# A change to a kernel

A Trainium2 kernel in raw Bass. Each change is traced through the code before it is run; then its result is given, and at the end why.

## The inputs

From the reference program:

~~~python
D_MODEL = 1024
BATCH = 1
SEQ = 256
DEPTH = 2
N_MIXERS = 4
N_PER_MIXER = tuple((DEPTH - m + N_MIXERS - 1) // N_MIXERS for m in range(N_MIXERS))
PLE_DIM = 256
ROPE_THETA = 10000.0
EPS = 1e-6
Q_BLOCK = 128
D_FF = (-((-8 * D_MODEL) // 3) + 255) // 256 * 256
GLA_HEADS = 4
GLA_DK = D_MODEL // 2
GLA_DV = D_MODEL
GLA_HK = GLA_DK // GLA_HEADS
GLA_HV = GLA_DV // GLA_HEADS
GLA_RANK = 16
GLA_TAU = 16.0
GLA_CHUNK = 64
GLA_IN = 2 * GLA_DK + 2 * GLA_DV + 2 * GLA_RANK
DIFF_HEAD_DIM = 64
DIFF_HEADS = D_MODEL // (2 * DIFF_HEAD_DIM)
DIFF_IN = 3 * D_MODEL
SSD_D_INNER = 2 * D_MODEL
SSD_HEAD_DIM = 64
SSD_HEADS = SSD_D_INNER // SSD_HEAD_DIM
SSD_GROUPS = 8
SSD_STATE = 128
SSD_CONV = 5
SSD_CHUNK = 128
SSD_CONV_DIM = SSD_D_INNER + 2 * SSD_GROUPS * SSD_STATE
SSD_IN = SSD_D_INNER + SSD_CONV_DIM + 2 * SSD_HEADS
DIL_PAIRS = ((128, 1), (512, 4), (2048, 16))
DIL_GROUPS = len(DIL_PAIRS)
DIL_HEADS = 16
DIL_HEAD_DIM = 64
DIL_WIDTH = DIL_HEADS * DIL_HEAD_DIM
def setup_inputs(seed=0):
    out = dict(first_inputs(seed))
    for name, value in second_inputs(seed + 1).items():
        if name != "x":
            out[name + "_2"] = value
    return out
def setup_inputs(seed=0):
    import zlib
    import numpy as np
    out = dict(_drawn_inputs(seed))
    spreads = {}
    factors = {'ple_norm': 4.369,
     'gla_b_gate_f': 8.0,
     'gla_b_gate_b': 8.0,
     'diff_lam_q1': 4.683,
     'diff_lam_k1': 6.922,
     'diff_lam_q2': 3.745,
     'diff_lam_k2': 6.36,
     'norm_g_2': 4.069,
     'q_norm_g_2': 8.0,
     'k_norm_g_2': 8.0}
    for name, (base, spread) in spreads.items():
        noise = np.random.default_rng([zlib.crc32(name.encode()), seed]).standard_normal(out[name].shape)
        drawn = base * np.exp(spread * noise) if base else spread * noise
        out[name] = jnp.asarray(drawn.astype(out[name].dtype))
    for name, factor in factors.items():
        out[name] = (out[name] * factor).astype(out[name].dtype)
    return out
~~~

## The kernel

This version passes the check below. Parts that the changes do not touch are left out, as marked.

~~~python
import math
from contextlib import ExitStack
import numpy as np
import concourse.bass as bass
from concourse import mybir
from concourse.alu_op_type import AluOpType as ALU
F32 = mybir.dt.float32
F32R = mybir.dt.float32r
U32 = mybir.dt.uint32
ACT = mybir.ActivationFunctionType
AXX = mybir.AxisListType.X
P = 128
SEQ, D = 256, 1024
TT = SEQ // P
KT = D // P
NW = 512
EPS = 1e-6
FF = (-((-8 * D) // 3) + 255) // 256 * 256
# ... lines 19 to 21 left out
HALF = D // 2
GLA_H, GLA_HK, GLA_HV, GLA_C, GLA_R = 4, 128, 256, 64, 16
GLA_K = GLA_H * GLA_HK
DF_H, DF_HD = 8, 64
LAMBDA_INIT = 0.8 - 0.6 * math.exp(-0.3)
MB_H, MB_HD = 16, 64
CONV_K = 3
IN, OUT = KT // 2, [KT // 4] * 4
# ... lines 30 to 42 left out
CV_OUT = CV_IN + 8
# ... lines 44 to 47 left out
for _n in TILES:
    END.append(END[-1] + _n)
UNITS = END[-1]
Z_COLS = 2 * GLA_R * KT
RAW, RING = 4, 8
AHEAD = 6
def plan(first, tiles, steps, ends_first=False):
    base = END[first]
    found = [(base + u, 1, n, step, arg) for u, row in steps.items() for n, (step, arg) in enumerate(row)]
    found += [(END[first + t + 1], 0 if ends_first else 2, 0, "tile", t) for t in range(tiles)]
    return [(u, step, arg) for u, _, _, step, arg in sorted(found, key=lambda x: x[:3])]
GLA_PLAN = plan(GLA_IN, 7, {
    3: [("zT", 0)], 5: [("gates", 0)], 6: [("expabs", 0)], 7: [("ln", 0)], 10: [("qkT", 0)],
    11: [("cumulate", 0)], 12: [("cumulate", 1)], 14: [("kDT", 0)], 15: [("kDT", 1), ("scores", 0)],
    16: [("scores", 1)], 17: [("states", 0)], 19: [("states", 1), ("out", 0)], 20: [("y", 0)],
    21: [("out", 1)], 22: [("states", 2), ("y", 1)], 23: [("states", 3)], 24: [("half", 0), ("out", 2)],
    25: [("out", 3)], 26: [("y", 2), ("y", 3)], 28: [("half", 1)]}, ends_first=True)
_steps = {1: [("second", 0)], 21: [("av", 0), ("av", 1), ("osq", 0), ("av", 2), ("av", 3), ("osq", 1)],
          22: [("osums", 0)], 23: [("norm", 0), ("pair", 0)],
          24: [("pair", 1)], 25: [("av", 4), ("av", 5), ("osq", 2)], 26: [("av", 6), ("av", 7), ("osq", 3)]}
for _h, _u in enumerate((14, 16, 17, 18, 20, 21, 22, 23)):
    for _step, _at in (("scores", _u), ("soft", _u + 1), ("aT", _u + 2)):
        _steps.setdefault(_at, []).append((_step, _h))
for _n, _u in enumerate(((6, 5, 6, 8, 9), (8, 10, 12, 13, 14), (13, 15, 16, 17, 18), (18, 17, 18, 19, 20))):
    for _step, _at in zip((("sums", _n), ("rope", _n), ("add", _n), ("qkT", 2 * _n), ("qkT", 2 * _n + 1)), _u):
        _steps.setdefault(_at, []).append(_step)
for _u, _step in ((22, ("osums", 1)), (23, ("norm", 1)), (26, ("osums", 2)),
                  (27, ("norm", 2)), (27, ("osums", 3)), (27, ("pair", 2)), (28, ("norm", 3)), (28, ("pair", 3))):
# ... lines 76 to 91 stand in the diff
K_ID, K_TRI, K_MASK, K_COS, K_SIN, K_DIST, N_CONST = 0, 128, 384, 640, 768, 896, 896 + 384
R_GQ, R_GK, R_LAM, N_ROWS = 0, 128, 256, 512
T_BANKS = (4, 5, 6, 7)
class Count:
    def __init__(self, sem):
        self.sem, self.value, self.turn, self.rate = sem, {}, None, {}
    def up(self, name, by=1):
        self.value[name] = self.value.get(name, 0) + by
        return self.value[name]
    def wait(self, eng, name, value):
        if self.turn is not None:
            eng.wait_ge(self.sem(name), self.turn * self.rate[name] + value)
# ... lines 104 to 106 left out
        self.turn, self.rate, self.before = turn, rate, dict(self.value)
# ... lines 108 to 113 left out
def build(nc, stream, x, p, cols_d, rows_d, consts_d, wgate_d, out):
    ctx = ExitStack()
    with ctx:
        def sb(name, shape, dt=F32, scope=ctx):
            return scope.enter_context(nc.sbuf_tensor(name, shape, dt))
        sems = {}
        def sem(name):
            if name not in sems:
                sems[name] = ctx.enter_context(nc.semaphore(name))
            return sems[name]
        bank = [ctx.enter_context(nc.psum_tensor(f"bank{b}", [P, NW], F32)) for b in range(8)]
        raw = sb("raw", [P, RAW, 2 * NW])
        whi = sb("whi", [P, RING, 2 * NW], F32R)
        wlo = sb("wlo", [P, RING, 2 * NW], F32R)
        h = sb("h", [P, TT, D])
        X = (sb("x_hi", [P, KT, SEQ], F32R), sb("x_lo", [P, KT, SEQ], F32R))
        Y = (sb("y_hi", [P, KT, SEQ], F32R), sb("y_lo", [P, KT, SEQ], F32R))
# ... lines 131 to 135 left out
        junk = sb("junk", [P, NW])
# ... lines 137 to 142 left out
        ident = consts[:, K_ID:K_ID + P]
# ... lines 144 to 148 left out
        qkT = sb("gla_qkT", [P, 2, GLA_H * SEQ], scope=s)
        qE = sb("gla_qE", [P, 2, GLA_H * SEQ], scope=s)
        kE = sb("gla_kE", [P, 2, GLA_H * SEQ], scope=s)
        gv = sb("gla_v", [P, TT, D], scope=s)
        gr = sb("gla_r", [P, TT, D], scope=s)
        gtmp = sb("gla_tmp", [P, 4, NW], scope=s)
        wg = sb("gla_wgate", [33, 2 * GLA_K], scope=s)
        zT = sb("gla_zT", [33, SEQ], scope=s)
# ... lines 157 to 161 left out
        probs = qkT[:, 0, :].rearrange("p (t n) -> p t n", t=TT)
# ... lines 163 to 172 left out
        sig = sb("ple_gate", [P, TT, NW], scope=s)
        gated = sb("ple_gated", [P, TT, NW], scope=s)
        s.close()
        s = phase()
        dtok = sb("df_tok", [P, 2, TT, NW], scope=s)
        dsq = sb("df_sq", [P, TT, NW], scope=s)
        dp = sb("df_p", [P, 2, 2, TT, SEQ], scope=s)
        daT = sb("df_aT", [P, 4, NW], scope=s)
        dm2 = sb("df_m2", [P, TT, NW], scope=s)
        dT = sb("df_qkT", [P, 2, DF_H, SEQ], scope=s)
        dv = sb("df_v", [P, TT, D], scope=s)
        do = sb("df_o", [P, TT, D], scope=s)
# ... lines 185 to 187 left out
        dstat = sb("df_stat", [P, DF_H, 16], scope=s)
        lam = sb("df_lam", [P, 8], scope=s)
        s.close()
        s = phase()
        cact = sb("cv_act", [P, 2, TT, 2, P], scope=s)
        cprod = sb("cv_prod", [P, 2, TT, 2, P], scope=s)
        cu = sb("cv_u", [P, 2, SEQ + CONV_K - 1], scope=s)
        cc = sb("cv_c", [P, 4, SEQ], scope=s)
        s.close()
        s = phase()
        mtok = sb("mb_tok", [P, 2, TT, NW], scope=s)
        msq = sb("mb_sq", [P, TT, NW], scope=s)
# ... lines 200 to 209 stand in the diff
        msum = sb("mb_sum", [P, TT, MB_H], scope=s)
        mrec = sb("mb_rec", [P, TT, MB_H], scope=s)
        s.close()
        O_BANK = (4, 4, 4, 7)
        GLA_Y_BANKS = (((5, 6), 0), ((7, 4), 4))
        DF_Y_BANK = (7, 7, 4, 5)
        def gla_gain(kt):
            return cols[:, C_GLA + kt % 2:C_GLA + kt % 2 + 1]
        block = ctx.enter_context(nc.Block())
        def layer(n):
            return (FFN_IN0, FFN_OUT0, PLE0) if n == 0 else (FFN_IN1, FFN_OUT1, PLE1)
        @block.sync
        def _(sp):
            for n in range(4):
                at = slice(n * SEQ, (n + 1) * SEQ)
                sp.dma_start(h[:, :, at], x.rearrange("(t p) d -> p t d", p=P)[:, :, at]).then_inc(sem(f"x_in{n}"), 16)
                if n == 0:
                    sp.dma_start(ident, consts_d[:, K_ID:K_ID + P]).then_inc(sem("ident_in"), 16)
# ... lines 228 to 234 left out
            sp.dma_start(rows[:, :], rows_d.to_broadcast([P, N_ROWS])).then_inc(sem("rows_in"), 16)
# ... lines 236 to 249 left out
        def _(pool):
# ... lines 251 to 257 left out
            def row_norm(j):
                pool.wait_ge(sem("stats"), 4 * (j + 1))
                step(nc.gpsimd.tensor_tensor(ms[:, j, 0, :], stats[:, j, 0, :], stats[:, j, 1, :], ALU.add))
                power(ms[:, j, 0, :], ms[:, j, 1, :], rstd[:, j, :], TT, 1.0 / D).then_inc(sem("rstd"), 1)
# ... lines 262 to 267 left out
            for hd in range(GLA_H):
                pool.wait_ge(sem("gla_sq"), TT * (hd + 1))
                both = slice(hd, TT * GLA_H, GLA_H)
# ... lines 271 to 279 left out
            def df_cos(m):
                for k in range(TT):
                    xt = dtok[:, m % 2, k, :].rearrange("p (a e) -> p a e", a=4)
                    pool.wait_ge(sem("df_swap"), TT * m + k + 1)
                    cos = rot[:, (0, 1, 1, 0)[m], 0, k, :].unsqueeze(1).to_broadcast([P, 4, P])
# ... lines 285 to 299 left out
            for _, what, arg in DF_PLAN:
                if what == "sums":
# ... lines 302 to 308 left out
            for t in range(4):
                pool.wait_ge(sem("mb_ss"), TT * (t + 1))
                power(mss[:, 0, :], mss[:, 1, :], mss[:, 2, :], TT * 8, 1.0 / MB_HD).then_inc(sem("mb_rstd"), 1)
        @block.scalar
        def _(act):
            c = Count(sem)
            pos = [0]
            A = nc.scalar.activation
            def split_to(end):
                for u in range(pos[0], min(end, UNITS)):
# ... lines 319 to 322 left out
                    A(whi[:, u % RING, 0:w], raw[:, u % RAW, 0:w], ACT.Copy).then_inc(sem("w_hi"), 1)
                pos[0] = max(pos[0], min(end, UNITS))
            def lhs_hi(dst, gain, banks, kt0=None):
                kt0 = 2 * (banks[0] - T_BANKS[0]) if kt0 is None else kt0
                for n, b in enumerate(banks):
                    c.wait(act, "lhs_filled", c.up("lhs_filled"))
                    kt = kt0 + 2 * n
                    for k in range(2):
                        scale = 1.0 if gain is None else gain(kt + k)
                        last = A(dst[0][:, kt + k, :], bank[b][:, k * SEQ:(k + 1) * SEQ], ACT.Copy, scale=scale)
                    last.then_inc(sem("lhs_hi"), 1)
# ... lines 334 to 385 left out
            for u, step, arg in GLA_PLAN:
# ... lines 387 to 389 left out
                elif step == "expabs":
                    for g in range(4):
                        act.wait_ge(sem("gla_abs"), g + 1)
                        A(gtmp[:, g, :], gtmp[:, g, :], ACT.Exp).then_inc(sem("gla_expabs"), 1)
                elif step == "ln":
                    for g in range(4):
                        act.wait_ge(sem("gla_expabs"), g + 1)
                        A(gtmp[:, g, :], gtmp[:, g, :], ACT.Ln, bias=1.0).then_inc(sem("gla_ln"), 1)
# ... lines 398 to 411 left out
                elif step == "kDT":
                    for g in (2 * arg, 2 * arg + 1):
                        act.wait_ge(sem("gla_kDt_filled"), g + 1)
                        A(kDt[:, arg, g % 2, :], bank[T_BANKS[g]][:, :], ACT.Copy).then_inc(sem("gla_kDt"), 1)
# ... lines 416 to 476 left out
            def df_tile(t):
# ... lines 478 to 486 left out
                for k in range(TT):
                    A(dsq[:, k, :], dtok[:, t % 2, k, :], ACT.Square).then_inc(sem("df_sq"), 1)
            def df_qkT(n):
                act.wait_ge(sem("df_T_filled"), n + 1)
                hd = 4 * (n // 4) + 2 * (n % 2)
                A(dT[:, (0, 1, 1, 0)[n // 2], hd:hd + 2, :], bank[7][:, :].rearrange("p (a s) -> p a s", a=2),
                  ACT.Copy).then_inc(sem("df_T"), 1)
            def df_exp(hd):
                if hd >= 2:
                    act.wait_ge(sem("df_aT_filled"), hd - 1)
                for m in range(2):
                    act.wait_ge(sem("df_max"), 4 * hd + 2 * (m + 1))
                    for q in range(TT):
                        col = q * 8 + 2 * (hd % 4) + m
                        A(dp[:, hd % 2, m, q, :], bank[4 + m][:, q * SEQ:(q + 1) * SEQ], ACT.Exp,
                          scale=dqr[:, hd // 4, col:col + 1], bias=dstat[:, hd, 4 + 2 * m + q:5 + 2 * m + q],
                          accum_out=dstat[:, hd, 8 + 2 * m + q:9 + 2 * m + q]).then_inc(sem("df_exp"), 1)
            def df_copy(hd):
# ... lines 505 to 507 left out
                A(daT[:, hd % 4, :], bank[6][:, :], ACT.Copy).then_inc(sem("df_aT"), 1)
            def df_out(hd):
                act.wait_ge(sem("df_av"), hd + 1)
                A(do[:, :, (hd - 1) * P:(hd + 1) * P], bank[7 - hd // 2 % 2][:, :].rearrange("p (q n) -> p q n", q=TT),
                  ACT.Copy).then_inc(sem("df_o"), 1)
            def df_osq(n):
# ... lines 514 to 517 left out
                A(dsq[:, :, n % 2 * SEQ:(n % 2 + 1) * SEQ], do[:, :, n * SEQ:(n + 1) * SEQ], ACT.Square)\
                    .then_inc(sem("df_osq"), 1)
            act.wait_ge(sem("df_lam"), 2)
            A(lam[:, 2:4], lam[:, 0:2], ACT.Exp).then_inc(sem("df_lamexp"), 1)
            for u, step, arg in DF_PLAN:
# ... lines 523 to 525 left out
                elif step == "qkT":
                    df_qkT(arg)
                elif step == "scores":
# ... lines 529 to 531 left out
                elif step == "av" and arg % 2 == 1:
# ... lines 533 to 535 left out
                elif step == "pair":
                    lhs_hi(X, lambda kt: cols[:, C_DF:C_DF + 1], (DF_Y_BANK[arg],), 2 * arg)
            ffn(1, Y)
            def conv_tile(t):
                split_to(END[t + 1] + AHEAD)
                c.wait(act, "w_used", END[t + 1])
                for k in range(TT):
                    A(cact[:, (t - CV_IN) % 2, k, 0, :], bank[2 * (t % 2) + k][:, 2 * P:3 * P], ACT.Copy,
                      scale=rstd[:, 6, k:k + 1])
                    A(cact[:, (t - CV_IN) % 2, k, 1, :], bank[2 * (t % 2) + k][:, 3 * P:4 * P], ACT.Silu,
# ... lines 546 to 558 left out
            def mb_tile(t):
                m = MB_QK.index(t) if t in MB_QK else None
                if m is not None:
                    if m >= 2:
                        act.wait_ge(sem("mb_T_filled"), 2 * (m - 1))
                    evacuate(MB_IN + t, 7, lambda k: mtok[:, m % 2, k, :], NW, "mb_in")
                    if m:
                        act.wait_ge(sem("mb_ss"), TT * m)
                    act.wait_ge(sem("mb_in"), TT * (t + 1))
                    for k in range(TT):
                        A(msq[:, k, :], mtok[:, m % 2, k, :], ACT.Square).then_inc(sem("mb_sq"), 1)
                elif t < 6:
                    evacuate(MB_IN + t, 7, lambda k: mv[:, k, t // 3 * NW:(t // 3 + 1) * NW], NW, "mb_in")
                else:
                    evacuate(MB_IN + t, 7, lambda k: mz[:, k, (t - 6) * NW:(t - 5) * NW], NW, "mb_in",
                             func=ACT.Silu)
            def mb_qkT(m):
                for b in range(2):
                    act.wait_ge(sem("mb_T_filled"), 2 * m + b + 1)
                    blk = 4 * (m // 2) + 2 * b
                    A(mT[:, m % 2, blk:blk + 2, :], bank[4 + b][:, :].rearrange("p (a s) -> p a s", a=2),
                      ACT.Copy, scale=mgain[:, m % 2:m % 2 + 1]).then_inc(sem("mb_T"), 1)
            def mb_exp(hd):
                act.wait_ge(sem("mb_max"), hd + 1)
                if hd >= 4:
                    act.wait_ge(sem("mb_pT_filled"), hd - 3)
                for q in range(TT):
                    lo, hi = (0, P) if q == 0 else (P, 3 * P)
                    A(mp[:, hd % 4, lo:hi], ms2[:, hd % 2, lo:hi], ACT.Exp, bias=mstat[:, hd % 2, 2 + q:3 + q],
# ... lines 588 to 596 stand in the diff
                if step == "tile":
                    mb_tile(arg)
                elif step == "qkT":
                    mb_qkT(arg)
                elif step == "exp":
# ... lines 602 to 609 stand in the diff
            c = Count(sem)
            pos = [0]
            V = nc.vector
            def split_to(end):
                for u in range(pos[0], min(end, UNITS)):
                    c.wait(dve, "w_hi", u + 1)
                    w = Z_COLS if u == 0 else 2 * NW
                    V.tensor_tensor(wlo[:, u % RING, 0:w], raw[:, u % RAW, 0:w],
                                    whi[:, u % RING, 0:w].bitcast(F32), ALU.subtract).then_inc(sem("w_lo"), 1)
                pos[0] = max(pos[0], min(end, UNITS))
            def lhs_lo(dst, gain, banks, kt0=None):
                kt0 = 2 * (banks[0] - T_BANKS[0]) if kt0 is None else kt0
                for n, b in enumerate(banks):
                    c.wait(dve, "lhs_hi", c.up("lhs_hi"))
                    kt = kt0 + 2 * n
                    if gain is None:
                        V.tensor_tensor(dst[1][:, kt:kt + 2, :], bank[b][:, :].rearrange("p (k s) -> p k s", k=2),
                                        dst[0][:, kt:kt + 2, :].bitcast(F32), ALU.subtract)\
                            .then_inc(sem("lhs"), 1)
                        continue
                    for k in range(2):
                        last = V.scalar_tensor_tensor(dst[1][:, kt + k, :], bank[b][:, k * SEQ:(k + 1) * SEQ],
                                                      gain(kt + k), dst[0][:, kt + k, :].bitcast(F32),
                                                      ALU.mult, ALU.subtract)
                    last.then_inc(sem("lhs"), 1)
            def norm_gain(j):
                return lambda kt: cols[:, C_NORM + j * KT + kt:C_NORM + j * KT + kt + 1]
# ... lines 637 to 642 left out
            def mixer_out(tile, j, dst):
                residual(tile, 0)
                split_to(END[tile + 1] + 2 + AHEAD)
                lhs_lo(dst, norm_gain(j), (4, 5))
                residual(tile + 1, 1)
                split_to(END[tile + 2] + 1 + AHEAD)
                lhs_lo(dst, norm_gain(j), (6, 7))
            def parts_out(out, j, dst):
                residual(out + 2, 0)
                split_to(END[out + 4] - 1 + AHEAD)
                lhs_lo(dst, norm_gain(j), (4, 5))
                residual(out + 3, 1)
                split_to(END[out + 4] + 1 + AHEAD)
                lhs_lo(dst, norm_gain(j), (6, 7))
            V.memset(zT[32:33, :], 1.0).then_inc(sem("gla_ones"), 1)
            split_to(1)
            dve.wait_ge(sem("cols_in"), 16)
            lhs_lo(X, norm_gain(0), (4, 5, 6, 7))
            split_to(4)
            def gla_grown(d):
                dve.wait_ge(sem("gla_qkT"), 4)
                dve.wait_ge(sem("gla_exp"), 4 * (d + 1))
                V.tensor_tensor(qE[:, d, :], qkT[:, 0, :], grown[:, 0, :], ALU.mult).then_inc(sem("gla_gated"), 1)
                V.tensor_tensor(kE[:, d, :], qkT[:, 1, :], grown[:, 1, :], ALU.mult).then_inc(sem("gla_gated"), 1)
# ... lines 667 to 670 left out
                V.tensor_tensor(kD[:, d, :].rearrange("p (a i) -> p a i", i=GLA_C),
                                kE[:, d, :].rearrange("p (a i) -> p a i", i=GLA_C),
                                decay[:, d, :].unsqueeze(2).to_broadcast([P, GLA_H * 4, GLA_C]), ALU.mult)\
                    .then_inc(sem("gla_gated"), 1)
            def gla_probs(d):
# ... lines 676 to 680 left out
                for t in range(TT):
# ... lines 682 to 685 left out
                    mask = consts[:, K_MASK + d * P:K_MASK + (d + 1) * P].bitcast(U32).unsqueeze(1)\
                        .to_broadcast([P, GLA_H, P])
# ... lines 688 to 712 left out
            def gla_y(hd):
                dve.wait_ge(sem("gla_rstd"), hd + 1)
                dve.wait_ge(sem("gla_in"), 8 + 4 * (hd // 2))
                for t in range(TT):
                    at = slice(hd * GLA_HV, (hd + 1) * GLA_HV)
# ... lines 718 to 720 left out
            for u, step, arg in GLA_PLAN:
                split_to(u + AHEAD if u > END[GLA_IN + 1] + 2 else u + 1)
                if step == "zT":
# ... lines 724 to 731 left out
                    V.tensor_copy(zT[0:32, :], bank[0][0:32, 0:SEQ]).then_inc(sem("gla_z"), 1)
# ... lines 733 to 747 left out
                elif step == "ln":
                    for g in range(4):
                        at = slice((g // 2) * GLA_K, (g // 2 + 1) * GLA_K)
# ... lines 751 to 764 left out
            def ffn(n, src):
# ... lines 766 to 774 left out
                def parts(t, kt, at):
# ... lines 776 to 782 left out
                    V.tensor_tensor(M[1][:, bass.ds(kt, 2), :], src_ap, M[0][:, bass.ds(kt, 2), :].bitcast(F32),
                                    ALU.subtract).then_inc(sem("ffn_lhs"), 1)
# ... lines 785 to 803 left out
                V.tensor_tensor(PT[1][:, :, :], bank[6][:, :].rearrange("p (k s) -> p k s", k=2),
                                PT[0][:, :, :].bitcast(F32), ALU.subtract).then_inc(sem("pT"), 1)
# ... lines 806 to 879 left out
            def df_lambda():
                dve.wait_ge(sem("df_lamexp"), 1)
                V.tensor_tensor(lam[:, 4:5], lam[:, 3:4], lam[:, 2:3], ALU.subtract).then_inc(sem("df_lam"), 1)
                dve.wait_ge(sem("df_lam"), 3)
                V.tensor_scalar(lam[:, 5:6], lam[:, 4:5], LAMBDA_INIT, None, ALU.subtract).then_inc(sem("df_lam"), 1)
# ... lines 885 to 916 left out
            def df_y(n):
# ... lines 918 to 920 left out
                V.tensor_tensor(o4, o4, f4.unsqueeze(3).to_broadcast([P, TT, 2, P]), ALU.mult)\
# ... lines 922 to 924 left out
            for u, step, arg in DF_PLAN:
                split_to(u + AHEAD)
                if step == "sums":
# ... lines 928 to 932 left out
                elif step == "scores":
# ... lines 934 to 940 left out
                elif step == "pair":
                    lhs_lo(X, lambda kt: cols[:, C_DF:C_DF + 1], (DF_Y_BANK[arg],), 2 * arg)
            parts_out(DF_OUT, 4, Y)
            ffn(1, Y)
# ... lines 945 to 954 left out
            def conv_parts(t, blk, at):
                par = (t - CV_IN) % 2
                b = T_BANKS[par]
                split_to(at + AHEAD)
                c.wait(dve, "cv_T_filled", c.up("cv_T_filled"))
                def tap(k):
                    return cols[:, bass.ds(blk * CONV_K + (C_CONV + k), 1)]
# ... lines 962 to 971 left out
                step(V.tensor_scalar(Y[0][:, bass.ds(blk, 1), :], cc[:, 3, :].unsqueeze(1), 1.0, None, ALU.mult))
                V.tensor_tensor(Y[1][:, bass.ds(blk, 1), :], cc[:, 3, :].unsqueeze(1),
                                Y[0][:, bass.ds(blk, 1), :].bitcast(F32), ALU.subtract).then_inc(sem("cv_lhs"), 1)
# ... lines 975 to 991 left out
            V.tensor_scalar(mgain[:, 0:1], cols[:, C_QG:C_QG + 1], MB_HD ** -0.5, None, ALU.mult)
            V.tensor_copy(mgain[:, 1:2], cols[:, C_KG:C_KG + 1]).then_inc(sem("mb_gain"), 1)
            def mb_max(hd):
                slope = 2.0 ** (-8.0 * (hd + 1) / MB_H)
                dve.wait_ge(sem("mb_scores"), hd + 1)
                if hd >= 2:
                    dve.wait_ge(sem("mb_exp"), TT * (hd - 1))
                V.scalar_tensor_tensor(ms2[:, hd % 2, 0:3 * P], consts[:, K_DIST:K_DIST + 3 * P], slope,
                                       bank[4 + hd % 2][:, 0:3 * P], ALU.mult, ALU.add)\
                    .then_inc(sem("mb_biased"), 1)
                dve.wait_ge(sem("mb_biased"), hd + 1)
                V.tensor_reduce(mstat[:, hd % 2, 0:1], ms2[:, hd % 2, 0:P], AXX, ALU.max)
                V.tensor_reduce(mstat[:, hd % 2, 1:2], ms2[:, hd % 2, P:3 * P], AXX, ALU.max)\
                    .then_inc(sem("mb_rowmax"), 1)
# ... lines 1006 to 1026 stand in the diff
                    head_sums(arg, msq, mss, "mb_sq", "mb_ss", "mb_rstd")
# ... lines 1028 to 1040 stand in the diff
                dve.wait_ge(sem("last"), t + 1)
                V.tensor_tensor(h[:, t, HALF:], h[:, t, HALF:], bank[2 * ((MB_OUT + 3) % 2) + t][:, :], ALU.add)\
                    .then_inc(sem("h_new"), 1)
        @block.tensor
        def _(pe):
            c = Count(sem)
            T = nc.tensor
            free = {}
            def claim(b):
                if b in free:
                    c.wait(pe, *free[b])
            def product(tile, lhs, signal, kt0=0, need=None, hooks=(), beside=None, part=None):
# ... lines 1053 to 1055 left out
                for k in range(n):
# ... lines 1057 to 1060 left out
                    if k == 0 and part != 1:
                        claim(pair)
                        claim(pair + 1)
# ... lines 1064 to 1067 left out
                    for t in range(TT):
                        for kk in range(2):
                            kt = kt0 + 2 * k + kk
                            for i, (a, w) in enumerate(((0, whi), (0, wlo), (1, whi))):
                                last = T.matmul(bank[pair + t][:, :],
                                                lhs[a][:, kt, t * P:(t + 1) * P],
                                                w[:, u % RING, kk * NW:(kk + 1) * NW],
# ... lines 1075 to 1077 left out
                            last.then_inc(sem("last"), 1)
                    if u != UNITS - 1:
                        last.then_inc(sem("w_used"), 1)
                if signal is not None:
                    for t in range(TT):
                        free[pair + t] = (signal, c.up(signal))
            def lhs_T(src, banks, kt0=None):
                need = []
                kt0 = 2 * (banks[0] - T_BANKS[0]) if kt0 is None else kt0
                for n, b in enumerate(banks):
                    claim(b)
                    for k in range(2):
                        for t in range(TT):
                            kt = kt0 + 2 * n + k
                            last = T.transpose(bank[b][:, k * SEQ + t * P:k * SEQ + (t + 1) * P],
                                               src[:, t, kt * P:(kt + 1) * P], ident)
                    last.then_inc(sem("lhs_filled"), 1)
                    free[b] = ("lhs", c.up("lhs"))
                    need.append(free[b])
                return need
            def h_T(half, version):
                pe.wait_ge(sem("h_new"), 4 * (version - 1) + 2 * (half + 1))
                return lhs_T(h, (4, 5) if half == 0 else (6, 7))
            def parts(tile, lhs, need, beside, version=None):
                got = []
                for part in range(2):
                    for t in range(2):
                        hooks = [(1, lambda: got.extend(h_T(0, version)))] if version and part == t == 1 else ()
                        product(tile + 2 * part + t, lhs, "h_new" if part else None, kt0=4 * part, part=part,
                                need=need if t == 0 else None, beside=beside, hooks=hooks)
                return got
            def chained(tile, lhs, signal, version, need=None, hooks=()):
                got = []
                product(tile, lhs, signal, need=need, hooks=hooks)
                product(tile + 1, lhs, signal, hooks=[(2, lambda: got.extend(h_T(0, version)))])
                return got
            pe.wait_ge(sem("ident_in"), 16)
            need = []
            for n in range(4):
                pe.wait_ge(sem(f"x_in{n}"), 16)
                need += lhs_T(h, (T_BANKS[n],))
            def z_product():
                pe.wait_ge(sem("w_lo"), 1)
                for kt in range(KT):
                    c.wait(pe, *need[kt // 2])
                    for i, (a, w) in enumerate(((0, whi), (0, wlo), (1, whi))):
                        last = T.matmul(bank[0][0:2 * GLA_R, 0:SEQ], w[:, 0, kt * 2 * GLA_R:(kt + 1) * 2 * GLA_R],
                                        X[a][:, kt, :], start=kt == i == 0, stop=kt == KT - 1 and i == 2)
                last.then_inc(sem("w_used"), 1)
                free[0] = ("gla_zT", 1)
            def z_factors():
                pe.wait_ge(sem("gla_diag"), 3)
                claim(4)
                for t in range(TT):
                    last = T.matmul(bank[4][0:2 * GLA_R, t * P:(t + 1) * P], gtmp[:, 2, 0:2 * GLA_R],
                                    gtmp[:, t, 0:P], start=True, stop=True)
                last.then_inc(sem("gla_factors"), 1)
                free[4] = ("gla_zT", 1)
# ... lines 1136 to 1179 left out
            def gla_scores(d):
                for t in range(TT):
                    g = 2 * d + t
                    claim(T_BANKS[g])
                    for hd in range(GLA_H):
                        at = slice(hd * SEQ + t * P, hd * SEQ + (t + 1) * P)
# ... lines 1186 to 1208 left out
            def gla_o(hd):
# ... lines 1210 to 1214 left out
                for t in range(TT):
                    at = slice(t * GLA_HV, (t + 1) * GLA_HV)
# ... lines 1217 to 1220 left out
                    for n, (ch, d) in enumerate(inter):
                        r = (ch % 2) * GLA_C
                        last = T.matmul(bank[b][r:r + GLA_C, at],
                                        qE[:, d, hd * SEQ + ch * GLA_C:hd * SEQ + (ch + 1) * GLA_C],
                                        st[:, ch - 1 if d == 0 else 5 - ch, :], start=False, stop=True,
                                        skip_group_check=True)
# ... lines 1227 to 1255 left out
            got = parts(GLA_OUT, Y, gla_halves, gla_beside, 1)
            def ffn(n, src, got):
# ... lines 1258 to 1294 left out
                half0 = []
# ... lines 1296 to 1309 left out
            def df_T(n):
# ... lines 1311 to 1313 left out
                for k in range(2):
                    for tt in range(TT):
                        last = T.transpose(bank[7][:, k * SEQ + tt * P:k * SEQ + (tt + 1) * P],
                                           dtok[:, t % 2, tt, (2 * b + k) * P:(2 * b + k + 1) * P], ident)
                last.then_inc(sem("df_T_filled"), 1)
                free[7] = ("df_T", n + 1)
            def df_scores(hd):
                if hd % 2 == 0:
                    pe.wait_ge(sem("df_T"), (3, 4, 7, 8)[hd // 2])
                claim(4)
                claim(5)
                for q in range(TT):
                    for m in range(2):
                        r = slice(m * DF_HD, (m + 1) * DF_HD)
                        last = T.matmul(bank[4 + m][:, q * SEQ:(q + 1) * SEQ], dT[r, 0, hd, q * P:(q + 1) * P],
                                        dT[r, 1, hd, :], start=True, stop=True)
                        if q == TT - 1:
                            last.then_inc(sem("df_scores"), 1)
                            free[4 + m] = ("df_exp", 4 * hd + 2 * (m + 1))
            def df_aT(hd):
                pe.wait_ge(sem("df_a"), TT * (hd + 1))
                claim(6)
                for k in range(TT):
                    for q in range(TT):
                        last = T.transpose(bank[6][:, k * SEQ + q * P:k * SEQ + (q + 1) * P],
                                           dp[:, hd % 2, 0, q, k * P:(k + 1) * P], ident)
                last.then_inc(sem("df_aT_filled"), 1)
                free[6] = ("df_aT", hd + 1)
            def df_av(hd):
# ... lines 1343 to 1346 left out
                if hd % 2 == 0:
                    claim(b)
                for q in range(TT):
                    for k in range(TT):
                        last = T.matmul(bank[b][:, q * SEQ + (hd % 2) * P:q * SEQ + (hd % 2 + 1) * P],
# ... lines 1352 to 1354 left out
                if hd % 2 == 1:
                    free[b] = ("df_o", hd // 2 + 1)
            df_half0, df_pairs = list(half) + [None, None], [None] * 4
            def df_beside(u):
                for at, step, arg in DF_PLAN:
                    if at != u:
                        continue
                    if step == "second":
                        df_half0[2:4] = h_T(1, 3)
                    elif step == "qkT":
                        df_T(arg)
                    elif step == "scores":
# ... lines 1367 to 1369 left out
                    elif step == "av":
                        df_av(arg)
                    elif step == "pair":
                        pe.wait_ge(sem("df_y"), arg + 1)
                        df_pairs[arg:arg + 1] = lhs_T(do, (DF_Y_BANK[arg],), 2 * arg)
            product(DF_IN, Y, "df_in", need=df_half0, beside=df_beside)
            for t in range(1, 6):
                product(DF_IN + t, Y, "df_in", beside=df_beside)
            half = ffn(1, Y, parts(DF_OUT, X, df_pairs, df_beside, 4))
            def cv_T(t):
                b = T_BANKS[(t - CV_IN) % 2]
                c.wait(pe, "cv_prod", TT * (t - CV_IN + 1))
                claim(b)
                for m in range(2):
                    for tt in range(TT):
                        last = T.transpose(bank[b][:, m * SEQ + tt * P:m * SEQ + (tt + 1) * P],
                                           cprod[:, (t - CV_IN) % 2, tt, m, :], ident)
                last.then_inc(sem("cv_T_filled"), 1)
                free[b] = ("cv_lhs", c.up("cv_lhs"))
            more3 = list(half) + [None, None]
# ... lines 1390 to 1399 left out
            for b, (name, value) in list(free.items()):
                free[b] = (name, value + {"cv_prod": 4, "cv_lhs": 2}.get(name, 0))
            product(CV_IN + 7, X, "cv_prod", hooks=[(2, lambda: cv_T(CV_IN + 6))])
            got = chained(CV_OUT, Y, "h_new", 7, need=[("cv_lhs", 2 * (k + 1)) for k in range(4)],
                          hooks=[(2, lambda: cv_T(CV_IN + 7))])
            def mb_T(m):
                pe.wait_ge(sem("mb_unit"), TT * (m + 1))
                for b in range(2):
                    claim(4 + b)
                    for k in range(2):
                        for tt in range(TT):
                            last = T.transpose(bank[4 + b][:, k * SEQ + tt * P:k * SEQ + (tt + 1) * P],
# ... lines 1412 to 1427 stand in the diff
                for n in range(3):
# ... lines 1429 to 1450 stand in the diff
                        continue
                    if step == "second":
                        half0[2:4] = h_T(1, 7)
                    elif step == "qkT":
                        mb_T(arg)
                    elif step == "scores":
                        mb_scores(arg)
                    elif step == "pT":
# ... lines 1459 to 1467 stand in the diff
            parts(MB_OUT, Y, halves, mb_beside)
def _units(w, tiles):
    k = w.shape[0]
    return np.concatenate([w[:, t].reshape(k // 256, 2, P, NW).transpose(0, 2, 1, 3).reshape(k // 256, P, 2 * NW)
                           for t in tiles])
def _plain(n):
    return [slice(t, t + NW) for t in range(0, n, NW)]
def _ordered(width, *tiles):
    return [slice(t * width, (t + 1) * width) for t in tiles]
def _parts(w):
    return np.concatenate([_units(w[k:k + HALF], _plain(D)) for k in (0, HALF)])
def _grouped(n, parts, of):
# ... lines 1480 to 1488 left out
    half = DF_HD // 2
# ... lines 1490 to 1498 left out
def kernel(**inputs):
# ... lines 1500 to 1503 left out
    z = gla[:, 3 * D:3 * D + 2 * GLA_R].reshape(KT, P, 2 * GLA_R).transpose(1, 0, 2).reshape(P, -1)
    first = np.zeros((1, P, 2 * NW), np.float32)
    first[0, :, :z.shape[1]] = z
    def layer(n):
        gate, proj = _units(a["ple_w_gate"][n], _plain(D)), _units(a["ple_w_proj"][n], _plain(D))
        return [_units(a["ffn_w_in"][n], _grouped(2 * FF, 2, 256)), _units(a["ffn_w_out"][n], _plain(D)),
                gate[:KT // 2], proj[:1], gate[KT // 2:], proj[1:]]
    stream = np.concatenate(
        [first, _units(gla, _ordered(NW, 0, 1, 2, 4, 3, 5)), _parts(a["gla_w_out"][0])] + layer(0)
        + [_units(a["diff_w_in"][0], _ordered(NW, 0, 2, 3, 1, 4, 5)), _parts(a["diff_w_out"][0])] + layer(1)
        + [_units(a["conv_w_in_2"][0], _grouped(4 * D, 4, P)), _units(a["conv_w_out_2"][0], _plain(D)),
           _units(a["attn_w_in_2"][0], _ordered(NW, 0, 2, 4, 1, 3, 5, 6, 7)), _parts(a["attn_w_out_2"][0])])
    norms = [a["norm_mix"][0], a["norm_ffn"][0], a["ple_norm"][0], a["norm_mix"][1], a["norm_ffn"][1],
             a["ple_norm"][1], a["norm_g_2"][0], a["norm_g_2"][1]]
    cols = np.concatenate(
        [g.reshape(-1, P).T for g in norms + [a["gla_g_out"][0], a["diff_g_sub"][0]]]
        + [np.concatenate([a[g][0]] * 2)[:, None] for g in ("q_norm_g_2", "k_norm_g_2")]
        + [a["conv_w_2"][0].reshape(CONV_K, KT, P).transpose(2, 1, 0).reshape(P, -1)], 1)
# ... lines 1522 to 1531 left out
    out = nc.dram_tensor("out", (SEQ, D), F32, kind="ExternalOutput").ap()
# ... lines 1533 to 1535 left out
    return r.results[0]["out"].reshape(1, SEQ, D)
~~~

## The check

Each version is built for the chip and then run in the instruction-level simulator with its race detector on. The run must end, and the outputs must be finite and agree with the reference within bounds. A version can fail by a data race, a semaphore race, a deadlock, NaN or inf, wrong values, a read of memory that it has not written, or a refusal by the build. The simulator fills memory that was never written with NaN and refuses most reads of bytes that still belong to an earlier tile.

## Change 1, to the kernel above

~~~diff
--- before.py
+++ after.py
@@ -76,16 +76,16 @@
     _steps.setdefault(_u, []).append(_step)
 DF_PLAN = plan(DF_IN, 6, _steps, ends_first=True)
 MB_QK = (0, 1, 3, 4)
-_steps = {1: [("second", 0)], 12: [("qkT", 1)]}
-for _h in range(MB_H):
-    _u = 12 + _h if _h < 8 else 16 + _h
-    _pT = _u + (3 if _h < 14 else 2)
-    for _step, _at in (("scores", _u), ("exp", _u + 1), ("pT", _pT), ("av", _pT + (2 if _h < 14 else 1))):
-        _steps.setdefault(_at, []).append((_step, _h))
-for _n, _u in enumerate(((4, 6, 8), (8, 10), (17, 19, 20), (20, 22, 23))):
-    for _step, _at in zip(("sums", "unit", "qkT"), _u):
-        _steps.setdefault(_at, []).append((_step, _n))
-for _u, _step in ((29, ("z", 0)), (31, ("half", 0)), (34, ("z", 1)), (35, ("half", 1))):
+MB_PAIRS, MB_GROUPS = MB_H // 2, MB_H // 4
+_steps = {1: [("second", 0)], 4: [("sums", 0)], 6: [("unit", 0)], 8: [("qkT", 0), ("sums", 1)], 10: [("unit", 1)],
+          11: [("qkT", 1)], 17: [("sums", 2)], 19: [("unit", 2)], 20: [("qkT", 2), ("sums", 3)], 22: [("unit", 3)],
+          23: [("qkT", 3)], 31: [("zT", 0)]}
+for _i, _u in enumerate((13, 15, 17, 19, 24, 26, 28, 30)):
+    for _step, _at, _arg in (("scores", _u, _i), ("exp", _u + 1, 2 * _i), ("exp", _u + 1, 2 * _i + 1),
+                             ("pT", _u + 2, 2 * _i), ("pT", _u + 3, 2 * _i + 1), ("av", _u + 4, _i)):
+        _steps.setdefault(_at, []).append((_step, _arg))
+for _u, _step in ((28, ("zn", 0)), (29, ("zn", 1)), (30, ("zn", 2)), (32, ("zn", 3)), (31, ("zT", 1)), (32, ("zT", 2)),
+                  (33, ("zT", 3)), (31, ("y", 0)), (31, ("y", 1)), (34, ("y", 2)), (35, ("y", 3))):
     _steps.setdefault(_u, []).append(_step)
 MB_PLAN = plan(MB_IN, 8, _steps)
 C_NORM, C_GLA, C_DF, C_QG, C_KG, C_CONV, N_COLS = 0, 64, 66, 67, 68, 69, 69 + KT * CONV_K
@@ -200,10 +200,10 @@
         mT = sb("mb_qkT", [P, 2, KT, SEQ], scope=s)
         mv = sb("mb_v", [P, TT, D], scope=s)
         mz = sb("mb_z", [P, TT, D], scope=s)
-        mo = sb("mb_o", [P, TT, D], scope=s)
+        moT = sb("mb_oT", [P, KT, SEQ], scope=s)
         ms2 = sb("mb_s", [P, 2, 3 * P], scope=s)
         mp = sb("mb_p", [P, 4, 3 * P], scope=s)
-        mpT = sb("mb_pT", [P, 3, 3 * P], scope=s)
+        mpT = sb("mb_pT", [P, 4, 3 * P], scope=s)
         mgain = sb("mb_gain", [P, 2], scope=s)
         mss = sb("mb_ss", [P, 3, TT * 8], scope=s)
         mstat = sb("mb_stat", [P, 2, 4], scope=s)
@@ -588,9 +588,21 @@
                       accum_out=msum[:, q, hd:hd + 1]).then_inc(sem("mb_exp"), 1)
             def mb_copy(hd):
                 act.wait_ge(sem("mb_pT_filled"), hd + 1)
-                if hd >= 3:
-                    act.wait_ge(sem("mb_av"), hd - 2)
-                A(mpT[:, hd % 3, :], bank[6][:, 0:3 * P], ACT.Copy).then_inc(sem("mb_pT"), 1)
+                if hd >= 4:
+                    act.wait_ge(sem("mb_av"), hd // 2 - 1)
+                A(mpT[:, hd % 4, :], bank[6][:, 0:3 * P], ACT.Copy).then_inc(sem("mb_pT"), 1)
+            def mb_oT(g):
+                act.wait_ge(sem("mb_av"), 2 * (g + 1))
+                A(moT[:, 2 * g:2 * g + 2, :], bank[7][:, :].rearrange("p (k s) -> p k s", k=2), ACT.Copy)\
+                    .then_inc(sem("mb_oT"), 1)
+            def mb_zT_last():
+                act.wait_ge(sem("mb_zT_filled"), MB_GROUPS)
+                act.wait_ge(sem("mb_ss"), TT * 4)
+                A(msq[:, 0, :], bank[5][:, :], ACT.Copy).then_inc(sem("mb_zT"), 1)
+            def mb_yhi(g):
+                for k in (2 * g, 2 * g + 1):
+                    act.wait_ge(sem("mb_y"), k + 1)
+                    A(Y[0][:, k, :], moT[:, k, :], ACT.Copy).then_inc(sem("mb_yhi"), 1)
             act.wait_ge(sem("mb_gain"), 1)
             for u, step, arg in MB_PLAN:
                 split_to(u + AHEAD + 1)
@@ -602,8 +614,12 @@
                     mb_exp(arg)
                 elif step == "pT":
                     mb_copy(arg)
-                elif step == "half":
-                    lhs_hi(Y, None, (4, 5) if arg == 0 else (6, 7))
+                elif step == "av" and arg % 2 == 1 and arg < MB_PAIRS - 1:
+                    mb_oT(arg // 2)
+                elif step == "zT" and arg == MB_GROUPS - 1:
+                    mb_zT_last()
+                elif step == "y":
+                    mb_yhi(arg)
             split_to(UNITS)
         @block.vector
         def _(dve):
@@ -1006,21 +1022,31 @@
                 dve.wait_ge(sem("mb_rowmax"), hd + 1)
                 V.tensor_scalar(mstat[:, hd % 2, 2:4], mstat[:, hd % 2, 0:2], -1.0, None, ALU.mult)\
                     .then_inc(sem("mb_max"), 1)
-            def mb_o(hd):
-                g = hd // 4
-                dve.wait_ge(sem("mb_exp"), TT * (hd + 1))
+            def mb_zn(g):
+                dve.wait_ge(sem("mb_exp"), TT * 4 * (g + 1))
                 V.reciprocal(mrec[:, :, 4 * g:4 * g + 4], msum[:, :, 4 * g:4 * g + 4]).then_inc(sem("mb_recip"), 1)
                 dve.wait_ge(sem("mb_recip"), g + 1)
-                dve.wait_ge(sem("mb_av"), hd + 1)
-                V.tensor_tensor(mo[:, :, g * SEQ:(g + 1) * SEQ].rearrange("p q (a e) -> p q a e", a=4),
-                                bank[7][:, :].rearrange("p (q a e) -> p q a e", q=TT, a=4),
-                                mrec[:, :, 4 * g:4 * g + 4].unsqueeze(3).to_broadcast([P, TT, 4, MB_HD]), ALU.mult)\
-                    .then_inc(sem("mb_o"), 1)
+                dve.wait_ge(sem("mb_in"), TT * (7 + g // 2))
+                z4 = mz[:, :, g * SEQ:(g + 1) * SEQ].rearrange("p q (a e) -> p q a e", a=4)
+                V.tensor_tensor(z4, z4, mrec[:, :, 4 * g:4 * g + 4].unsqueeze(3).to_broadcast([P, TT, 4, MB_HD]),
+                                ALU.mult).then_inc(sem("mb_zn"), 1)
             def mb_y(g):
-                dve.wait_ge(sem("mb_o"), 2 * (g + 1))
-                dve.wait_ge(sem("mb_in"), TT * (7 + g))
-                V.tensor_tensor(mz[:, :, g * NW:(g + 1) * NW], mz[:, :, g * NW:(g + 1) * NW],
-                                mo[:, :, g * NW:(g + 1) * NW], ALU.mult).then_inc(sem("mb_y"), 1)
+                dve.wait_ge(sem("mb_zT_filled"), g + 1)
+                if g < MB_GROUPS - 1:
+                    dve.wait_ge(sem("mb_oT"), g + 1)
+                else:
+                    dve.wait_ge(sem("mb_av"), MB_PAIRS)
+                    dve.wait_ge(sem("mb_zT"), 1)
+                for k in range(2):
+                    at = slice(k * SEQ, (k + 1) * SEQ)
+                    oT, zT_ = (moT[:, 2 * g + k, :], bank[4 + g % 2][:, at]) if g < MB_GROUPS - 1 \
+                        else (bank[7][:, at], msq[:, 0, at])
+                    V.tensor_tensor(moT[:, 2 * g + k, :], oT, zT_, ALU.mult).then_inc(sem("mb_y"), 1)
+            def mb_ylo(g):
+                for k in (2 * g, 2 * g + 1):
+                    dve.wait_ge(sem("mb_yhi"), k + 1)
+                    V.tensor_tensor(Y[1][:, k, :], moT[:, k, :], Y[0][:, k, :].bitcast(F32), ALU.subtract)\
+                        .then_inc(sem("mb_lhs"), 1)
             for u, step, arg in MB_PLAN:
                 split_to(u + AHEAD)
                 if step == "sums":
@@ -1028,13 +1054,13 @@
                 elif step == "unit":
                     head_unit(arg, mtok, mss, "mb_rstd", "mb_unit")
                 elif step == "scores":
-                    mb_max(arg)
-                elif step == "av" and arg % 4 == 3:
-                    mb_o(arg)
-                elif step == "z":
+                    mb_max(2 * arg)
+                    mb_max(2 * arg + 1)
+                elif step == "zn":
+                    mb_zn(arg)
+                elif step == "y":
                     mb_y(arg)
-                elif step == "half":
-                    lhs_lo(Y, None, (4, 5) if arg == 0 else (6, 7))
+                    mb_ylo(arg)
             split_to(UNITS)
             residual(MB_OUT + 2, 0)
             for t in range(TT):
@@ -1412,16 +1438,19 @@
                                                mtok[:, m % 2, tt, (2 * b + k) * P:(2 * b + k + 1) * P], ident)
                     last.then_inc(sem("mb_T_filled"), 1)
                     free[4 + b] = ("mb_T", 2 * m + b + 1)
-            def mb_scores(hd):
-                b = 4 + hd % 2
-                if hd % 8 == 0:
-                    pe.wait_ge(sem("mb_T"), 4 * (hd // 8 + 1))
-                claim(b)
-                r, blk = slice((hd % 2) * MB_HD, (hd % 2 + 1) * MB_HD), hd // 2
-                T.matmul(bank[b][:, 0:P], mT[r, 0, blk, 0:P], mT[r, 1, blk, 0:P], start=True, stop=True)
-                T.matmul(bank[b][:, P:3 * P], mT[r, 0, blk, P:SEQ], mT[r, 1, blk, :], start=True, stop=True)\
-                    .then_inc(sem("mb_scores"), 1)
-                free[b] = ("mb_biased", hd + 1)
+            def mb_scores(i):
+                if i % 4 == 0:
+                    pe.wait_ge(sem("mb_T"), 4 * (i // 4 + 1))
+                for m in range(2):
+                    claim(4 + m)
+                for q in range(TT):
+                    for m in range(2):
+                        r = slice(m * MB_HD, (m + 1) * MB_HD)
+                        last = T.matmul(bank[4 + m][:, (0, P)[q]:(P, 3 * P)[q]], mT[r, 0, i, q * P:(q + 1) * P],
+                                        mT[r, 1, i, 0:(q + 1) * P], start=True, stop=True)
+                        if q == TT - 1:
+                            last.then_inc(sem("mb_scores"), 1)
+                            free[4 + m] = ("mb_biased", 2 * i + m + 1)
             def mb_pT(hd):
                 pe.wait_ge(sem("mb_exp"), TT * (hd + 1))
                 claim(6)
@@ -1429,22 +1458,35 @@
                     last = T.transpose(bank[6][:, n * P:(n + 1) * P], mp[:, hd % 4, n * P:(n + 1) * P], ident)
                 last.then_inc(sem("mb_pT_filled"), 1)
                 free[6] = ("mb_pT", hd + 1)
-            def mb_av(hd):
-                if hd % 8 == 0:
-                    pe.wait_ge(sem("mb_in"), TT * (3 + 3 * (hd // 8)))
-                pe.wait_ge(sem("mb_pT"), hd + 1)
-                if hd % 4 == 0:
+            def mb_av(i):
+                if i % 4 == 0:
+                    pe.wait_ge(sem("mb_in"), TT * (3 + 3 * (i // 4)))
+                pe.wait_ge(sem("mb_pT"), 2 * (i + 1))
+                if i % 2 == 0:
                     claim(7)
-                at = [slice(q * SEQ + (hd % 4) * MB_HD, q * SEQ + (hd % 4 + 1) * MB_HD) for q in range(TT)]
-                T.matmul(bank[7][:, at[0]], mpT[:, hd % 3, 0:P], mv[:, 0, hd * MB_HD:(hd + 1) * MB_HD],
-                         start=True, stop=True)
+                c0 = i % 2 * SEQ
+                for k in range(TT):
+                    for m in range(2):
+                        hd = 2 * i + m
+                        last = T.matmul(bank[7][m * MB_HD:(m + 1) * MB_HD, c0 + k * P:c0 + SEQ],
+                                        mv[:, k, hd * MB_HD:(hd + 1) * MB_HD],
+                                        mpT[:, hd % 4, 2 * k * P:(k + 2) * P],
+                                        start=k == 0, stop=True, skip_group_check=True)
+                last.then_inc(sem("mb_av"), 1)
+                if i % 2 == 1:
+                    free[7] = ("mb_oT", i // 2 + 1)
+            def mb_zT(g):
+                b = 4 + g % 2
+                pe.wait_ge(sem("mb_zn"), g + 1)
+                claim(b)
                 for k in range(2):
-                    last = T.matmul(bank[7][:, at[1]], mpT[:, hd % 3, (k + 1) * P:(k + 2) * P],
-                                    mv[:, k, hd * MB_HD:(hd + 1) * MB_HD], start=k == 0, stop=k == 1)
-                last.then_inc(sem("mb_av"), 1)
-                if hd % 4 == 3:
-                    free[7] = ("mb_o", hd // 4 + 1)
-            half0, halves = list(got) + [None, None], [None] * 4
+                    for t in range(TT):
+                        kt = 2 * g + k
+                        last = T.transpose(bank[b][:, k * SEQ + t * P:k * SEQ + (t + 1) * P],
+                                           mz[:, t, kt * P:(kt + 1) * P], ident)
+                last.then_inc(sem("mb_zT_filled"), 1)
+                free[b] = ("mb_y", 2 * (g + 1))
+            half0, halves = list(got) + [None, None], [("mb_lhs", 2 * (g + 1)) for g in range(MB_GROUPS)]
             def mb_beside(u):
                 for at, step, arg in MB_PLAN:
                     if at != u:
@@ -1459,9 +1501,8 @@
                         mb_pT(arg)
                     elif step == "av":
                         mb_av(arg)
-                    elif step == "half":
-                        pe.wait_ge(sem("mb_y"), arg + 1)
-                        halves[2 * arg:2 * arg + 2] = lhs_T(mz, (4, 5) if arg == 0 else (6, 7))
+                    elif step == "zT":
+                        mb_zT(arg)
             product(MB_IN, X, "mb_in", need=half0, beside=mb_beside)
             for t in range(1, 8):
                 product(MB_IN + t, X, "mb_in", beside=mb_beside)
~~~

### Trace

1. The hunks in order.
- Plan: MB steps rewritten. scores and av are now per pair of heads; zn, zT and y replace z and half.
- Buffers: mo becomes moT [P, 8, 256] of equal size; mpT grows from 3 to 4 slots, 1536 bytes a partition.
- ScalarE: mb_copy uses four slots; mb_oT, mb_zT_last and mb_yhi are new (bank 7, bank 5, msq, Y[0]; semaphores mb_oT, mb_zT, mb_yhi). The loop dispatches "zT" 3 and "y".
- VectorE: mb_zn (mrec, mz, mb_zn), mb_y (moT, banks 4/5/7, mb_y), mb_ylo (Y[1], mb_lhs).
- TensorE: mb_scores per pair, mb_av transposed into bank 7, mb_zT into banks 4/5, halves built from mb_lhs.

2. Unit numbers. `_units` makes k // 256 = 4 units per 512-column tile, so the 8 tiles of MB_IN span units 0 to 31. `plan(MB_IN, 8, _steps)` puts the tile event t at END[MB_IN+t+1] with kind 2: tile 6 at unit 28 after that unit's steps, and tile 7 at unit 32 after that unit's steps. TILES is left out, but the stream and `IN = KT // 2` both give 4.

3. Scores. Pair i uses banks 4 and 5, with rows 0-63 into bank 4 and rows 64-127 into bank 5. Does the new q, m order signal a head too early? The increment comes at q = 1, m = 0 then m = 1, so mb_scores 2i+1 and 2i+2 follow heads 2i and 2i+1. Matmuls complete in program order, so both q blocks are in. The two row tiles write different banks, so they do not collide there. The q = 0 operand covers keys 0:128 and the q = 1 operand keys 0:256, as before.

4. mb_av. For k = 0 the operand mpT[:, slot, 0:256] holds keys 0 for both query blocks, written to columns c0..c0+256. For k = 1, mpT[:, slot, 256:384] holds keys 1 for q = 1, written to c0+128..c0+256 without start. Does a later start wipe an open sum? Heads m = 0 and m = 1 write partitions 0-63 and 64-127, which are different quadrants. The Trainium skill's PSUM page says that first_mm clears bits for the bank on the written quadrants only, and not data. Pair i = 1 starts with c0 = 256 after pair 0 has finished both k, so only the bits of a finished sum are lost. The sums are right.

5. mpT slots. Head 4 waits for mb_av >= 4//2-1 = 1, which is pair 0, the reader of slots 0 and 1. Head 6 waits for 2, head 15 for 6 (pair 5, heads 10 and 11, slots 2 and 3). The reuse is guarded. In units, pT 4 is at 19 and av 0 at 17, so no stall closes on itself.

6. Operands of mb_y. For g < 3 they are moT in SBUF and bank 4+g%2; for g = 3 they are bank 7 and msq. Each has one PSUM input, which the PSUM page allows. moT for g = 3 is written before any read of it. Legal.

7. zn against the tile events. `dve.wait_ge(sem("mb_in"), TT * (7 + g // 2))` gives 14 for g = 0 and 1, and 16 for g = 2 and 3. The waits `act.wait_ge(sem("mb_in"), TT * (t + 1))` show two increments a tile, so 14 needs tile 6 and 16 needs tile 7. That matches mz, whose columns 512 and up come from `mz[:, k, (t - 6) * NW:...]` with t = 7. The evacuation is ScalarE's, inside `mb_tile`.
- zn 0 at unit 28: VectorE waits for tile 6, which ScalarE evacuates at the end of unit 28. Before it ScalarE has pT 10, which waits on TensorE. TensorE's claim of bank 6 needs mb_pT of an earlier head. It moves.
- zn 1 at unit 29: the same 14, already met.
- zn 2 at unit 30: the wait is 16, while tile 7's event is at unit 32. VectorE's row 30 is scores 7 (mb_max 14 and 15), then zn 2. So VectorE stops at zn 2 until ScalarE reaches the tile event of unit 32.

8. Can ScalarE reach unit 32? Row 31 is built as zT 0 (literal), then pT 13 (pair 6, u+3) and exp 14 and 15 (pair 7, u+1), then from the last loop zT 1, y 0, y 1. On ScalarE:
- pT 13 waits for TensorE's transpose, which waits for mb_exp 28; head 13's exp is in unit 29. Met.
- exp 14 and 15 wait for mb_max 15 and 16. VectorE issued those before zn 2. Met.
- zT 1 has no ScalarE branch (`arg == MB_GROUPS - 1` only).
- y 0 calls `mb_yhi(0)`, whose first line for k = 0 is `act.wait_ge(sem("mb_y"), 1)`.

Who increments mb_y? Only `V.tensor_tensor(moT[:, 2 * g + k, :], ...).then_inc(sem("mb_y"), 1)` in VectorE's mb_y, which VectorE reaches at its own y 0 in unit 31, after zn 2 of unit 30.

9. The cycle. VectorE sits at zn 2 and needs mb_in 16. The last two increments of mb_in come from ScalarE's tile 7. ScalarE sits at y 0 and needs mb_y 1, which comes from VectorE after zn 2. Each queue is in order, so neither can pass its wait. Could some other increment bring mb_in to 16? After tiles 0 to 6 it stands at 14, and only evacuate in mb_tile increments it. Could VectorE be released because TensorE still has work? TensorE can finish unit 31: zT 0 needs mb_zn 1 and mb_biased 15, zT 1 needs mb_zn 2 and mb_biased 16, all met. So tile 7's products may be complete in PSUM, but nobody drains them. The old plan had its second z at unit 34, after the unit-32 tile event, and its first half at 31 needed only tile 6; the new zn 2 lies before the event, with a ScalarE wait between them.

10. Remaining places, briefly. mb_zT 2 claims bank 4 on mb_y 2, and mb_zT 3 claims bank 5 on mb_y 4; both claims are stuck behind the same cycle. free[7] = ("mb_oT", 4) is never reached in count, but no later printed step claims bank 7. halves waits mb_lhs 2, 4, 6, 8, which mb_ylo supplies in that order. msq is rewritten by mb_zT_last only after mb_ss 8. No earlier race was found in steps 3 to 6.

11. Weighing. The cycle between VectorE's zn 2 and ScalarE's y 0 follows from the plan's fixed order and does not depend on timing, so it is met on every schedule. The earlier changed pieces trace clean. The forecast is a deadlock late in the attention mixer, with VectorE waiting on mb_in and ScalarE on mb_y.

Verdict before the run: it deadlocks (chance of passing: 4 in 100).

### Result

The version deadlocked.

~~~text
DeadlockException: Deadlock detected!
simulate(): machine quiescent with 11 timeline(s) still parked — deadlock:
  Core 0: DVE waits for ACT, ACT waits for DVE.
  The program has branches, so an instruction said to be still to come may never run.
  Core 0: DVE is stuck at I-3620 (TensorTensor, kernel.py:1031): mb_in (Sem170) is 14 and must be >= 16. ACT I-1881 (Activation, kernel.py:363) would add 1, but comes 10 instructions after I-1866, where ACT is stuck; 1 more instruction would add to it.
  Core 0: ACT is stuck at I-1866 (Activation, kernel.py:605): mb_y (Sem180) is 0 and must be >= 1. DVE I-3625 (TensorTensor, kernel.py:1044) would add 1, but comes 3 instructions after I-3620, where DVE is stuck; 7 more instructions would add to it.
  Core 0: SP is stuck at I-114 (DMACopy, kernel.py:246): h_new (Sem115) is 28 and must be >= 29. DVE I-3668 (TensorTensor, kernel.py:657) would add 1, but comes 28 instructions after I-3620, where DVE is stuck; 3 more instructions would add to it.
  Core 0: PE
~~~

## Trying a fix

Steps 8 and 9 found it: DVE waits in zn 2 for mb_in 16 at 14, and ACT waits in y 0 for mb_y 1 at 0. Moving zn 2 to unit 32, behind y 0 and y 1 yet ahead of zn 3 and zT 2, frees ACT to reach tile 7.

~~~diff
--- before.py
+++ after.py
@@ -85,5 +85,5 @@
                              ("pT", _u + 2, 2 * _i), ("pT", _u + 3, 2 * _i + 1), ("av", _u + 4, _i)):
         _steps.setdefault(_at, []).append((_step, _arg))
-for _u, _step in ((28, ("zn", 0)), (29, ("zn", 1)), (30, ("zn", 2)), (32, ("zn", 3)), (31, ("zT", 1)), (32, ("zT", 2)),
+for _u, _step in ((28, ("zn", 0)), (29, ("zn", 1)), (32, ("zn", 2)), (32, ("zn", 3)), (31, ("zT", 1)), (32, ("zT", 2)),
                   (33, ("zT", 3)), (31, ("y", 0)), (31, ("y", 1)), (34, ("y", 2)), (35, ("y", 3))):
     _steps.setdefault(_u, []).append(_step)
~~~

VectorE now serves y 0 and y 1 before it asks for mb_in 16. ScalarE then needs only pT 14, which TensorE's row 32 places before zT 2, and evacuates tile 7. No count or buffer changes. Moving y instead could starve the first output product of mb_lhs. The risk is a left-out ordering of need and beside in product, or a later race that the deadlock hid; both look small. Chance of passing: 87 in 100.

The patched version passed the check.

The run confirms the order: with zn 2 behind y 0 and y 1, the whole check passes; the patched version was not run on a chip. The patch cures the fault with one moved entry. It gives up the earlier place of zn 2, which now shares unit 32 with zn 3 and zT 2. An entry in unit 31 behind y 1 would give VectorE the same step order. That moving y could starve the first output product is a guess at left-out lines of `product`, and no run tested it.

## Why change 1 failed

An in-order engine must not meet a wait whose increment lies, on another engine, behind a wait that it has itself yet to serve. The order comes from the plan, with the strict FIFO queues for ScalarE and VectorE that the Trainium skill's PSUM page gives. Before the change, the second z stood at unit 34, behind the tile-7 event, and the half at unit 31 needed, of the two tiles that fill `mz`, tile 6 alone. A chip would hang too; this was not run.

The trace in hindsight. Steps 7 to 9 decided it, and they hold. Step 2 rested on TILES, left out, with 4 units taken from `_units` and `IN = KT // 2`. Steps 7 and 9 took the evacuation's two increments from the waits, because `evacuate` is left out. The first run confirms the count after seven tiles. It does not test the claims of steps 3 to 6 past the point of the stop, but the patched version keeps that code unchanged and passes the simulator.

To carry over. When steps move in a per-unit plan that several in-order engines share, list each engine's own order and check that no wait precedes, on its engine, the increment that the other engine needs to reach the awaited event. Here a VectorE step may wait for a tile before ScalarE's plan reaches that tile's event, as zn 2 in unit 32 does, as long as no ScalarE wait ahead of the evacuation needs an increment that VectorE gives only after that step.
